# A change to a kernel

A Trainium2 kernel in raw Bass. Each change is traced through the code before it is run; then its result is given, and at the end why.

## The inputs

From the reference program:

~~~python
D_MODEL = 1024
BATCH = 1
SEQ = 256
DEPTH = 2
HEAD_DIM = 64
H_MLA = 8
H_MOBA = 8
MLA_WIDTH = H_MLA * HEAD_DIM
MOBA_WIDTH = H_MOBA * HEAD_DIM
D_MIX = MLA_WIDTH + MOBA_WIDTH
Q_LORA = 256
KV_LORA = 128
NOPE_DIM = 64
ROPE_DIM = 32
V_DIM = HEAD_DIM
QK_DIM = NOPE_DIM + ROPE_DIM
ROPE_THETA = 10000.0
MOBA_BLOCK = 256
MOBA_TOPK = 3
Q_BLOCK = 128
MOBA_Q_CHUNK = 64
N_BUCKETS = 32
REL_MAX_DIST = 4096
EPS = 1e-6
IN_SPLITS = (Q_LORA, KV_LORA, ROPE_DIM, MLA_WIDTH, MOBA_WIDTH, MOBA_WIDTH, MOBA_WIDTH, MOBA_WIDTH)
IN_OFFSETS = (Q_LORA,
              Q_LORA + KV_LORA,
              Q_LORA + KV_LORA + ROPE_DIM,
              Q_LORA + KV_LORA + ROPE_DIM + MLA_WIDTH,
              Q_LORA + KV_LORA + ROPE_DIM + MLA_WIDTH + MOBA_WIDTH,
              Q_LORA + KV_LORA + ROPE_DIM + MLA_WIDTH + 2 * MOBA_WIDTH,
              Q_LORA + KV_LORA + ROPE_DIM + MLA_WIDTH + 3 * MOBA_WIDTH)
GRID_W = 64
BLOCK = 128
NA_HEADS = 8
NA_ROW_K = 8
NA_COL_K = 16
def setup_inputs(seed=0):
    out = dict(first_inputs(seed))
    for name, value in second_inputs(seed + 1).items():
        if name != "x":
            out[name + "_2"] = value
    return out
def setup_inputs(seed=0):
    import zlib
    import numpy as np
    out = dict(_drawn_inputs(seed))
    spreads = {}
    factors = {'norm_g': 4.2,
     'b_ada': 2.977,
     'mla_q_norm_g': 8.0,
     'mla_kv_norm_g': 3.878,
     'mla_q_g': 8.0,
     'mla_k_g': 8.0,
     'moba_q_g': 8.0,
     'moba_k_g': 8.0,
     'sw_sink_2': 21.624,
     'ffn2_post_g_2': 9.765,
     'ffn1_pre_g_2': 6.285,
     'ffn1_post_g_2': 8.0,
     'mix_pre_g_2': 2.815,
     'diff_lambda_k1_2': 7.085,
     'diff_subln_g_2': 4.478,
     'b_gate_2': 5.745,
     'mix_post_g_2': 4.425}
    for name, (base, spread) in spreads.items():
        noise = np.random.default_rng([zlib.crc32(name.encode()), seed]).standard_normal(out[name].shape)
        drawn = base * np.exp(spread * noise) if base else spread * noise
        out[name] = __import__('jax').numpy.asarray(drawn.astype(out[name].dtype))
    for name, factor in factors.items():
        out[name] = (out[name] * factor).astype(out[name].dtype)
    return out
~~~

## The kernel

This version passes the check below. Parts that the changes do not touch are left out, as marked.

~~~python
from contextlib import ExitStack
import numpy as np
import concourse.bass as bass
from concourse import mybir
F = mybir.dt.float32
R = mybir.dt.float32r
I32 = mybir.dt.int32
ALU = mybir.AluOpType
ACT = mybir.ActivationFunctionType
AX = mybir.AxisListType.X
DM = 1024
NL = 2
EPS = 1e-6
NEG = -1e30
D_FF = 2816
# ... lines 16 to 21 stand in the diff
def shape_constants():
    c = np.zeros((128, C_END), np.float32)
    p = np.arange(128)[:, None]
    c[:, C_ID:C_ID + 128] = np.eye(128)
# ... lines 26 to 29 left out
    col, key = p % 64, np.arange(64)[None, :]
    start = np.clip(col - 8, 0, 48)
# ... lines 32 to 49 left out
class Op:
    def __init__(self, eng, fn, after, sem):
        self.eng, self.fn, self.after, self.sem = eng, fn, after, sem
        self.val, self.mark = 0, sem is not None
class Queues:
    def __init__(self):
        self.q = {n: [] for n in ("pe", "act", "dve", "pool", "sp")}
    def put(self, eng, fn, after, sem=None):
        op = Op(eng, fn, [a for a in after if a is not None], sem)
        for a in op.after:
            a.mark = True
        self.q[eng].append(op)
        return op
    def number(self, sems):
        for eng, ops in self.q.items():
            n = 0
            for op in ops:
                if op.sem is None and op.mark:
# ... lines 68 to 70 left out
    def replay(self, eng, e):
        seen = {}
        for op in self.q[eng]:
            for a in op.after:
                sem = a.sem if a.sem is not None else self.sems[a.eng]
# ... lines 76 to 79 left out
            if op.sem is not None:
                ins.then_inc(op.sem, 16)
            elif op.mark:
                ins.then_inc(self.sems[eng], 1)
class Bank:
    def __init__(self, ap):
        self.ap, self.free = ap, []
class Ring:
    def __init__(self, items):
        self.items, self.n = items, 0
    def get(self):
        self.n += 1
        return self.items[(self.n - 1) % len(self.items)]
# ... lines 93 to 99 stand in the diff
    with ctx:
        def sb(name, shape, dt=F, where=ctx):
            return where.enter_context(nc.sbuf_tensor(name, shape, dt))
        def sem(name):
            return ctx.enter_context(nc.semaphore(name))
        banks = [Bank(ctx.enter_context(nc.psum_tensor(f"pb{i}", [128, 512], F))[:, :]) for i in range(8)]
        raw = [sb(f"raw{i}", [128, 1024]) for i in range(NRAW)]
        wh = [sb(f"wh{i}", [128, 1024], R) for i in range(NW)]
        wl = [sb(f"wl{i}", [128, 1024], R) for i in range(NW)]
        xt_h, xt_l = sb("xt_h", [128, 8, 256], R), sb("xt_l", [128, 8, 256], R)
        h = sb("h", [128, 2, DM])
        cst = sb("cst", [128, C_OH])
        rows = sb("rows", [128, 128])
        cols = sb("cols", [128, 128])
# ... lines 114 to 118 left out
        s_aux = {n: sem(f"s_{n}") for n in names}
        scratch = nc.dram_tensor("bias_scratch", (8, 512), F, kind="Internal").ap()
        plan = []
# ... lines 122 to 132 left out
        def _(e):
            q.replay("sp", e)
        @block.scalar
        def _(e):
            q.replay("act", e)
        @block.vector
        def _(e):
# ... lines 140 to 146 left out
def build(nc, d, out, q, plan, recording, banks, raw, wh, wl, xt_h, xt_l, h, cst, rows, cols, bc, st,
          s_raw, s_aux, scratch, sb, ov):
    tag = "r" if recording else ""
    def tile(where, name, shape, dt=F):
        return sb(name + tag, shape, dt, where)
    def mm(o, a, b, start, stop, after=()):
        return q.put("pe", lambda e: e.matmul(o, a, b, start=start, stop=stop), after)
    ident = cst[:, C_ID:C_ID + 128]
    def tr(o, a, after=()):
        n = a.shape[0]
        return q.put("pe", lambda e: e.transpose(o, a, ident[0:n, 0:n]), after)
    def act(o, a, func=ACT.Copy, after=(), **kw):
        return q.put("act", lambda e: e.activation(o, a, func, **kw), after)
    def ts(o, a, s1, s2, op0, op1, after=()):
        if op1 is None:
            return q.put("dve", lambda e: e.tensor_scalar(o, a, s1, None, op0), after)
        return q.put("dve", lambda e: e.tensor_scalar(o, a, s1, s2, op0, op1), after)
    def stt(o, a, s, b, op0, op1, after=()):
        return q.put("dve", lambda e: e.scalar_tensor_tensor(out=o, in0=a, scalar=s, in1=b, op0=op0, op1=op1), after)
    def tt(o, a, b, op, after=(), eng="dve"):
        return q.put(eng, lambda e: e.tensor_tensor(o, a, b, op), after)
    def ttr(o, a, b, scale, init, op0, op1, acc, after=()):
        return q.put("dve", lambda e: e.tensor_tensor_reduce(
            out=o, in0=a, in1=b, scale=scale, scalar=init, op0=op0, op1=op1, accum_out=acc), after)
    def copy(o, a, after=(), eng="dve"):
        return q.put(eng, lambda e: e.tensor_copy(o, a), after)
    def recip(o, a, after=()):
        return q.put("dve", lambda e: e.reciprocal(o, a), after)
    def red(o, a, op, after=()):
        return q.put("dve", lambda e: e.tensor_reduce(o, a, AX, op), after)
    counts = {}
    def dma(eng, o, a, name, after=()):
        s = s_aux[name]
        op = q.put(eng, lambda e: e.dma_start(o, a), after, s)
        counts[name] = counts.get(name, 0) + 16
        op.val = counts[name]
        return op
# ... lines 184 to 187 left out
    last_use = {}
    def view(buf, c):
        kk, n = plan[c][1:3]
        return buf[:, 0:kk * n].rearrange("p (k n) -> p k n", n=n)
    def issue_dmas():
        while state["dma"] < len(plan):
            c = state["dma"]
            if c >= NRAW and released.get(c - NRAW) is None:
                break
            src = plan[c][0]
            dst = view(raw[c % NRAW], c)
            op = q.put("sp", lambda e, dst=dst, src=src: e.dma_start(dst, src),
                       released.get(c - NRAW, ()), s_raw[c % NRAW])
            op.val = 16 * (c // NRAW + 1)
            loaded[c] = op
            state["dma"] += 1
# ... lines 204 to 213 stand in the diff
            free = last_use.get(w - NW)
            hop = act(hi, src, after=[loaded[c], free])
            lop = tt(lo, src, hi.bitcast(F), ALU.subtract, after=[loaded[c], hop, free])
            parts[c] = (hop, lop)
            released[c] = [hop, lop]
            issue_dmas()
    split_no = [0]
    def take(src, kk, n, whole=False):
        if recording:
            w = None if whole else split_no[0]
            split_no[0] += not whole
            plan.append((src, kk, n, whole, w))
            c = len(plan) - 1
            dummy = Op("pe", None, [], None)
            return c, raw[0][:, 0:kk * n].rearrange("p (k n) -> p k n", n=n), None, dummy, dummy
        c = state["take"]
        state["take"] += 1
        issue_splits(c + AHEAD)
        if whole:
            return c, view(raw[c % NRAW], c), None, loaded[c], None
        w = plan[c][4]
        return c, view(wh[w % NW], c), view(wl[w % NW], c), *parts[c]
    def done(c, op):
        if recording:
            return
        if plan[c][3]:
            released[c] = [op]
            issue_dmas()
        else:
            last_use[plan[c][4]] = op
# ... lines 244 to 246 left out
    rot = Ring(banks[4:7])
# ... lines 248 to 250 left out
    def fill():
        pace["credit"] += pace["rate"]
        while pace["credit"] >= 1 and filler:
            pace["credit"] -= 1
            filler.pop(0)()
        if not filler:
            pace["credit"] = 0.0
    def over(chunks):
        pace["rate"], pace["credit"] = len(filler) / chunks, 0.0
# ... lines 260 to 293 stand in the diff
            b = rot.get()
            for j in range(m):
                for t in range(2):
                    o = b.ap[:, j * 256 + t * 128:j * 256 + t * 128 + 128]
                    p = tr(o, src(c + j, t), after=after(c + j, t) + b.free)
            if affine is not None:
                reads = []
                for j in range(m):
                    a, s, ops = affine(c + j)
                    v = tmp.get()
                    m1 = ts(v, b.ap[:, j * 256:j * 256 + 256], a, s, ALU.mult, ALU.add, after=[p] + ops)
# ... lines 305 to 311 stand in the diff
                for j in range(m):
                    hop = act(x.hi[:, c0 + c + j, :], b.ap[:, j * 256:j * 256 + 256], scale=cscale(c + j),
                              after=[p] + x.last)
# ... lines 315 to 321 stand in the diff
                hi, lo = x.hi[:, c0 + c:c0 + c + m, :], x.lo[:, c0 + c:c0 + c + m, :]
# ... lines 323 to 330 stand in the diff
        if a % 768 + n > 768:
            a = (a // 768 + 1) * 768
        stat_no[0] = a + n
        return st[:, a % 768:a % 768 + n]
    halves = cols[:, 126:127]
    def rstd(ss, n, width, after):
        v = stat(n)
        a = ts(v, ss, 1.0 / width, EPS, ALU.mult, ALU.add, after=after)
        r = stat(n)
        return r, tt(r, v, halves.to_broadcast([128, n]) if n > 1 else halves, ALU.pow, after=[a, zc], eng="pool")
    L = range(NL)
    ld_id = dma("act", ident, d["consts"][:, C_ID:C_ID + 128], "id")
    at = 0
    row_of = {}
    for name, n in (("c", 8), ("norm_g", 16), ("b_ada", 48), ("ffn1_pre_g_2", 16), ("mix_pre_g_2", 16),
# ... lines 346 to 349 left out
        if at == 0:
            ld_c = op
        ld_rows = op
        at += n
    ld_cst = dma("act", cst[:, 128:], d["consts"][:, 128:C_OH], "cst")
    ld_x = dma("act", h[:, :, :], d["x"].rearrange("b (t p) n -> p (b t) n", p=128), "x")
# ... lines 356 to 368 left out
    def col(name, j):
        return cols[:, row_of[name] + j:row_of[name] + j + 1]
    zc = q.put("pool", lambda e: e.memset(cols[:, 126:128], -0.5), ())
# ... lines 372 to 374 left out
    b.free = [mk_ccol]
    b1 = ExitStack()
    ov.enter_context(b1)
    th = Ring([tile(b1, f"th{i}", [128, 512]) for i in range(2)])
    th_free = {}
# ... lines 380 to 400 left out
    xn = ob
# ... lines 402 to 411 left out
    dg_free = []
    def ada(l, j):
        wv = d["w_ada"][l].rearrange("(c p) n -> p c n", p=128)
        def one(kq):
            c, hi, lo, hop, lop = take(wv[:, 2 * kq:2 * kq + 2, j * 512:j * 512 + 512], 2, 512)
            lo = hi if lo is None else lo
            for k in range(2):
                kx = 2 * kq + k
# ... lines 420 to 426 left out
        def turn_row():
            b = rot.get()
            for f in range(4):
                p = mm(b.ap[:, f:f + 1], dg[0:2, f * 128:f * 128 + 128], cst[0:2, C_ONE:C_ONE + 1], True, True,
                       after=[mod_of["row"], ld_cst] + b.free)
            dg_free[:] = [p]
            bcol = cols[:, row_of["b_ada"] + l * 24 + j * 4:row_of["b_ada"] + l * 24 + j * 4 + 4]
            mod_of[l, j] = tt(mod[:, l, j * 4:j * 4 + 4], b.ap[:, 0:4], bcol, ALU.add, after=[p, mk_cols])
            b.free = [mod_of[l, j]]
# ... lines 436 to 438 left out
        for l, j in tiles[1:]:
            new = ada(l, j)
            steps[-1:] = [new[0], steps[-1]] + new[1:]
        return steps
# ... lines 443 to 448 stand in the diff
    for t in range(2):
        ld_pos = dma("pool", posi[:, t:t + 1], bass.AP(tensor=d["positions"].tensor, offset=128 * t, ap=[[1, 128], [1, 1]]),
                     "pos")
    posf = stat(2)
    a = copy(posf, posi[:, :], after=[ld_pos])
# ... lines 454 to 459 left out
    for t in range(2):
        a = ts(A0[:, t * 16:t * 16 + 16], cst[:, C_INV:C_INV + 16], posf[:, t:t + 1], None, ALU.mult, None,
# ... lines 462 to 464 left out
    for which in range(2):
        shift = 0.25 if which == 0 else 0.0
        a = ts(A1, A0, 1.0 / TWO_PI, shift, ALU.mult, ALU.add, after=prev)
        a = copy(angi, A1, after=[a])
        a = copy(A1, angi, after=[a])
        a = stt(A2, A1, -P1, A0, ALU.mult, ALU.add, after=[a])
        a = stt(A3, A1, -P2, A2, ALU.mult, ALU.add, after=[a])
        a = stt(A2, A1, -P3, A3, ALU.mult, ALU.add, after=[a])
        a = ts(A3, A2, 2.0 * shift * np.pi, float(np.float32(3.1415925)), ALU.add, ALU.min, after=[a])
        a = ts(ang[:, 5 + which, :], A3, float(np.float32(-3.1415925)), None, ALU.max, None, after=[a])
        prev = [a]
        turns.append(a)
# ... lines 477 to 506 stand in the diff
    def attention(units, o_dst, pbuf, ptbuf, turn_evac):
        line = [(t, i) for t in range(2) for i in range(len(units[t]))]
        n = len(line)
        sums = [stat(8), stat(8)]
        hold, sinks_of = {}, {}
        done_exp = [[], []]
        def scores(k):
            t, i = line[k]
            b = rot.get()
# ... lines 516 to 518 left out
            for j, u in enumerate(pr):
                last = mm(b.ap[:, j * 256:j * 256 + u["nk"]], u["q"], u["k"], True, True, after=u["ready"] + b.free)
            b.free = []
            tops, late = [], []
            for j, u in enumerate(pr):
                nk = u["nk"]
# ... lines 525 to 530 left out
            for u, (s, m, r) in zip(pr, tops):
                sm = sums[t][:, u["si"]:u["si"] + 1]
# ... lines 533 to 541 left out
        def turn(k):
            t, i = line[k]
            pr = units[t][i]
            pb, outs = hold[k]
            b = rot.get()
            pt = ptbuf.get()
            if "combine" in pr[0]:
                srcs = [(pb[:, 0:256], 256)]
            else:
                srcs = [(pb[:, j * 256:j * 256 + 256], pr[j]["nk"]) for j in range(2)]
            for j, (s, nk) in enumerate(srcs):
                for c in range(nk // 128):
                    p = tr(b.ap[:, j * 256 + c * 128:j * 256 + c * 128 + 128], s[:, c * 128:c * 128 + 128],
                           after=outs + b.free)
            pfree[id(pb)] = [p]
            nk, m = srcs[0][1], len(srcs)
            o = pt[:, :].rearrange("p (j n) -> p j n", n=256)[:, 0:m, 0:nk]
            i_ = b.ap[:, :].rearrange("p (j n) -> p j n", n=256)[:, 0:m, 0:nk]
            a = turn_evac(o, i_, [p] + ptfree.get(id(pt), []))
            b.free = [a]
            hold[k] = (pt, a, m, nk)
# ... lines 563 to 593 left out
        return act(o, i, after=after)
    def by_dve(o, i, after):
        return copy(o, i, after=after)
    same_rows = ((0, 2), (1, 3), (4, 6), (5, 7))
    in_turn = ((0, 1), (2, 3), (4, 5), (6, 7))
    def pair(unit, heads):
        return [[[unit(a, t), unit(b, t)] for a, b in heads] for t in range(2)]
    def squares(src, nh, hd, after):
# ... lines 602 to 604 left out
        ss = stat(nh)
        r = red(ss, w.rearrange("p (h d) -> p h d", d=hd), ALU.add, after=[a])
        th_free[id(v)] = [r]
# ... lines 608 to 613 left out
    for l in L:
        ac = tile(b1, f"ac{l}", [128, 8])
        g8 = cols[:, row_of["norm_g"] + l * 8:row_of["norm_g"] + l * 8 + 8]
        mk_a = stt(ac[:, :], mod[:, l, 8:16], 1.0, g8, ALU.add, ALU.mult, after=[mod_of[l, 3], mk_cols])
        if l:
            xready = rows_norm()
        to_xt(lambda c, t: xn[:, t, c * 128:c * 128 + 128], 8, x, 0, lambda c, t: [xready[t]],
              affine=lambda c, ac=ac, l=l: (ac[:, c:c + 1], mod[:, l, c:c + 1], [mk_a]), tmp=xtmp)
        w_in = d["w_in"][l]
        ready = {}
        def evac_to(dst, key, scale=None):
            def f(t, ps, op):
                kw = {} if scale is None else {"scale": scale[t]}
                a = act(dst(t), ps, after=[op], **kw)
# ... lines 628 to 634 stand in the diff
        crd = []
        for t in range(2):
            (s1, a1), (s2, a2) = squares(z0[:, t, 0:256], 1, 256, [ready["z", t]]), squares(
                z0[:, t, 256:384], 1, 128, [ready["z", t]])
            r1, o1 = rstd(s1, 1, 256, [a1])
            r2, o2 = rstd(s2, 1, 128, [a2])
            crd.append((r1, o1, r2, o2))
        for t, (r1, o1, r2, o2) in enumerate(crd):
            n1 = ts(z0[:, t, 0:256], z0[:, t, 0:256], r1, None, ALU.mult, None, after=[o1])
            n2 = ts(z0[:, t, 256:384], z0[:, t, 256:384], r2, None, ALU.mult, None, after=[o2])
            crd[t] = [n1, n2]
        if l == 0:
            b = rot.get()
# ... lines 648 to 656 left out
        def moba_norm(nm, off, t):
            s = qkv[:, t, off:off + 512]
            ss, a = squares(s, 8, 64, [ready[nm, t]])
            r, ro = rstd(ss, 8, 64, [a])
            s3 = s.rearrange("p (h d) -> p h d", d=64)
            return lambda: nb.update({(nm, t): tt(s3, s3, bh(r, 8, 64), ALU.mult, after=[ro])})
        def rope1(v, nh, t, after):
            w = th.get()
            r3 = w[:, 0:nh * 32].rearrange("p (h d) -> p h d", d=32)
            a1 = tt(r3[:, :, 0:16], v[:, :, 16:32], bg(rope[:, t, 32:48], nh), ALU.mult,
                    after=after + [mk_rope] + th_free.get(id(w), []))
            a2 = tt(r3[:, :, 16:32], v[:, :, 0:16], bg(rope[:, t, 48:64], nh), ALU.mult, after=after)
# ... lines 669 to 674 left out
        def mla_q(t):
            got = [ready["q0", t], ready["q1", t]]
# ... lines 677 to 712 left out
        def turn_heads(src, nblk, dst, width, after, war, scale=1.0):
            got = None
            for j in range(0, nblk, 2):
# ... lines 716 to 721 left out
                got = act(dst[0:width, j:j + m, :],
# ... lines 723 to 735 left out
        def evac_silu(off):
            def f(t, ps, op):
                v = th.get()
                a = act(v[:, :], ps, ACT.Tanh, after=[op] + th_free.get(id(v), []), scale=0.5)
                o = stt(sg[:, t, off:off + 512], v[:, :], 1.0, ps, ALU.add, ALU.mult, after=[a])
                th_free[id(v)] = [o]
                ready["g", off, t] = o
                return [o]
            return f
        gemm(x, 0, 8, w_in, 928, 512, evac_to(lambda t: qkv[:, t, 0:512], "qb"))
        to_xt(lambda c, t: z0[:, t, c * 128:c * 128 + 128], 3, xc, 0, lambda c, t: crd[t],
              cscale=lambda c, l=l: col("mla_q_norm_g", 2 * l + c) if c < 2 else col("mla_kv_norm_g", l))
        for f in [moba_norm("qb", 0, t) for t in range(2)]:
            f()
        gemm(x, 0, 8, w_in, 1440, 512, evac_to(lambda t: qkv[:, t, 512:1024], "kb"))
        for f in [moba_norm("kb", 512, t) for t in range(2)]:
            f()
# ... lines 753 to 758 stand in the diff
        kk_ = turn_heads(lambda j, t: qkv[:, t, 512 + j * 128:512 + j * 128 + 128], 4, kt, 128,
                         lambda t: [nb["kb", t]], [mk_gp], scale=gp[:, 2 * l:2 * l + 1])
        vr = [ready["vb", 0], ready["vb", 1]]
        def moba_unit(hh, t):
            rows_ = slice(64 * (hh % 2), 64 * (hh % 2) + 64)
            nk = 128 * (t + 1)
            return {"q": qt[rows_, hh // 2, t * 128:t * 128 + 128], "k": kt[rows_, hh // 2, 0:nk], "nk": nk,
                    "bias": mbias[:, hh, 128 - 128 * t:256], "nscale": -0.125, "ready": [kq, kk_],
                    "bready": [mk_mbias], "dv": 64, "o": hh, "si": hh, "vready": vr,
                    "v": lambda k: qkv[:, k, 1024 + hh * 64:1024 + hh * 64 + 64]}
        filler += attention(pair(moba_unit, same_rows), head_out(512, "moba"), pbuf, ptbuf, by_act)
# ... lines 770 to 788 left out
        kk2 = turn_heads(lambda j, t: mk[:, t, j * 96:j * 96 + 96], 8, kt, 96, lambda t: nm_["k", t], [moba_done, mk_gp],
                         scale=gp[0:96, 2 * l + 1:2 * l + 2])
        kvr = [ready["kv0", 0], ready["kv1", 0], ready["kv0", 1], ready["kv1", 1]]
        def mla_unit(hh, t):
            nk = 128 * (t + 1)
# ... lines 794 to 816 left out
        for j2 in range(2):
            g_cp = act(gate[:, j2 * 512:j2 * 512 + 512], gb[j2].ap[:, :], after=gmm + [o_ready["mla", 1]])
            gb[j2].free = [g_cp]
        to_xt(lambda c, t: ob[:, t, c * 128:c * 128 + 128], 8, x, 0, lambda c, t: [sgo[t]])
        h_new = {}
        def evac_out(n0, l=l):
            def f(t, ps, op):
                v = th.get()
                a = tt(v[:, :], ps, gate[:, n0:n0 + 512], ALU.mult, after=[op, g_cp] + th_free.get(id(v), []))
                o = tt(h[:, t, n0:n0 + 512], h[:, t, n0:n0 + 512], v[:, :], ALU.add, after=[a])
                th_free[id(v)] = [o]
                h_new[t, n0] = o
# ... lines 829 to 835 stand in the diff
    ov.enter_context(b2)
    th = Ring([tile(b2, f"ti{i}", [128, 512]) for i in range(3)])
    th_free.clear()
    ring = [tile(b2, f"ring{i}", [128, DM]) for i in range(2)]
# ... lines 840 to 842 left out
    settled = [h_new[t, n] for t in range(2) for n in (0, 512)] + list(x.last)
    def bcast(name, l, n0, n, phase=None):
        i = ring_no[0] % 2
        ring_no[0] += 1
        a = d[name][l]
        op = dma("pool", ring[i][:, 0:n], bass.AP(tensor=a.tensor, offset=a.offset + n0, ap=[[0, 128], [1, n]]),
# ... lines 849 to 877 stand in the diff
        ss = stat(4)
        got, part = {}, {}
        def evac(n0):
            def f(t, ps, op):
                v = th.get()
                k = 2 * t + n0 // 512
                a = act(v[:, :], ps, ACT.Square, after=[op] + th_free.get(id(v), []), accum_out=ss[:, k:k + 1])
                th_free[id(v)] = [a]
                o = tt(yg[:, t, n0:n0 + 512], ps, g[:, n0:n0 + 512], ALU.mult, after=[op, a, g_op])
                got[t, n0] = (a, o)
                if n0 == 0:
# ... lines 889 to 915 stand in the diff
        sgt = Ring([tile(fx, f"sgt{i}{l}{pre}", [128, 2, 512]) for i in range(2)])
        hid = Ring([tile(fx, f"hid{i}{l}{pre}", [128, 2, 512]) for i in range(2)])
        yg = tile(fx, f"yg{l}{pre}", [128, 2, DM])
        hid_free = {}
        wg, wd = d[w_gu][l], d[w_down][l]
        pend = []
        for j in range(6):
# ... lines 923 to 925 left out
            def ev_gate(t, ps, op, sgv=sgv, s_ok=s_ok, n=n):
                v = th.get()
                a = act(v[:, 0:n], ps, ACT.Tanh, after=[op] + kr[t] + th_free.get(id(v), []),
                        scale=keep[:, 2 + t:3 + t])
                o = stt(sgv[:, t, 0:n], v[:, 0:n], 1.0, ps, ALU.add, ALU.mult, after=[a] + settled)
                th_free[id(v)] = [o]
                s_ok[t] = o
                return [o]
            def ev_up(t, ps, op, sgv=sgv, hv=hv, s_ok=s_ok, h_ok=h_ok, n=n):
                o = stt(hv[:, t, 0:n], ps, keep[:, 4 + t:5 + t], sgv[:, t, 0:n], ALU.mult, ALU.mult,
# ... lines 936 to 942 stand in the diff
            def later(j=j, n=n, hv=hv, h_ok=h_ok):
# ... lines 944 to 958 stand in the diff
        qts = [tile(mx, f"mqt{i}{l}", [128, 4, 256]) for i in range(2)]
        kts = [tile(mx, f"mkt{i}{l}", [128, 4, 256]) for i in range(2)]
        nab = tile(mx, f"nab{l}", [128, 48, 64])
        G = tile(mx, f"G{l}", [128, 48, 64])
        merged = G[:, :, :].rearrange("p a b -> p (a b)")[:, 0:2048].rearrange("p (t n) -> p t n", t=2)
        O = tile(mx, f"O{l}", [128, 2, 512])
        xb = XT(tile(mx, f"xb_h{l}", [128, 4, 256], R), tile(mx, f"xb_l{l}", [128, 4, 256], R))
        xb.last = list(settled)
        pbufs = Ring([tile(mx, f"p2_{i}{l}", [128, 512]) for i in range(3)])
        pts = Ring([tile(mx, f"pt2_{i}{l}", [128, 512]) for i in range(2)])
        w_in = d["w_in_2"][l]
        ready = {}
# ... lines 971 to 976 left out
        def ev(dst, key, src=lambda ps: [ps]):
            def f(t, ps, op):
                for o, i in zip(dst(t), src(ps)):
                    a = act(o, i, after=[op] + kr[t] + ev.war, scale=keep[:, t:t + 1])
                ready[key, t] = a
                return [a]
            return f
        ev.war = list(settled)
        def turn2(src, nblk, dst, after, war):
            got = None
            for j in range(0, nblk, 2):
# ... lines 988 to 993 left out
                got = act(dst[:, j:j + m, :], b.ap[:, 0:m * 256].rearrange("p (c n) -> p c n", n=256),
                          after=[p] + war)
                b.free = [got]
            return got
        o_ready = {}
        def head_out(key):
            def f(t, ps, sums, last, outs):
                rec = stat(8)
                a = recip(rec, sums, after=outs)
                o = tt(O[:, t, :].rearrange("p (h d) -> p h d", d=64), ps.rearrange("p (h d) -> p h d", d=64),
                       bh(rec, 8, 64), ALU.mult, after=[a, last] + xb_turned + settled)
                o_ready[key, t] = [o]
                return [o]
# ... lines 1007 to 1013 stand in the diff
        rb_ = turn2(lambda j, t: A[:, t, 512 + j * 128:512 + j * 128 + 128], 4, kts[0],
                    lambda t: [ready["ka", t]], settled)
        nabh = nab[:, :, :].rearrange("p (h u) w -> p h (u w)", u=6)
        def na_unit(hh, t):
            rw = slice(64 * (hh % 2), 64 * (hh % 2) + 64)
            return {"q": qts[0][rw, hh // 2, t * 128:t * 128 + 128], "k": kts[0][rw, hh // 2, :], "nk": 256,
                    "bias": nabh[:, hh, (2 - 2 * t) * 64:(2 - 2 * t) * 64 + 256], "nscale": -0.125,
                    "ready": [ra, rb_], "bready": [mk_nab], "dv": 64, "o": hh, "si": hh, "vready": [ready["va", 0], ready["va", 1]],
                    "v": lambda k: A[:, k, 1024 + hh * 64:1024 + hh * 64 + 64]}
        filler.extend(attention(pair(na_unit, same_rows), head_out("a"), pbufs, pts, by_act))
        over(6)
        def rope2(v, nh, t, after):
# ... lines 1026 to 1029 left out
            a1 = tt(r3[:, :, 0:32], v[:, :, 32:64], bg(sinb[:, 0:32], nh), ALU.mult,
                    after=after + th_free.get(id(w), []))
            a2 = tt(r3[:, :, 32:64], v[:, :, 0:32], bg(sinb[:, 32:64], nh), ALU.mult, after=after)
# ... lines 1033 to 1036 left out
        def branch(n, o_src, oready):
            out_ = {}
            def turn_o():
                to_xt(lambda c, t: o_src[:, t, c * 128:c * 128 + 128], 4, xb, 0, lambda c, t: oready[t])
            for n0 in (0, 512):
                i, bgt, b_op = bcast("b_gate_2", l, n * DM + n0, 512)
                tg = {}
                def ev_gate(t, ps, op):
# ... lines 1045 to 1048 left out
                    a2 = act(w[:, :], v[:, :], ACT.Tanh, after=[a] + sgt_free.get(id(w), []), scale=0.5)
# ... lines 1050 to 1069 left out
        m_ready = {}
# ... lines 1071 to 1077 left out
        ev.war = o_ready["a", 1] + list(settled)
# ... lines 1079 to 1100 left out
        ro = {}
        def c_rope(nm, off, t):
            ro[nm, t] = [rope2(A[:, t, off:off + 512].rearrange("p (h d) -> p h d", d=64), 8, t, [ready[nm, t]])]
        for i, nm in enumerate(("qc", "kc")):
# ... lines 1105 to 1117 left out
        def combine(pb, outs, sums):
# ... lines 1119 to 1121 left out
            a1 = tt(f, rc[:, 1:2], neg_lam, ALU.mult, after=[a, mk_lam])
            a2 = ts(pb[:, 256:512], pb[:, 256:512], f, None, ALU.mult, None, after=[a1])
# ... lines 1124 to 1133 left out
        def diff_out(t, ps, sums, last, outs):
            v = th.get()
            a = act(v[:, :], ps, ACT.Square, after=[last] + th_free.get(id(v), []))
            ss = stat(4)
            r = red(ss, v[:, :].rearrange("p (h d) -> p h d", d=128), ALU.add, after=[a])
            th_free[id(v)] = [r]
            rr, ro_ = rstd(ss, 4, 128, [r])
            o3 = O[:, t, :].rearrange("p (h d) -> p h d", d=128)
            a = tt(o3, ps.rearrange("p (h d) -> p h d", d=128), bh(rr, 4, 128), ALU.mult,
                   after=[ro_, last] + turned_a)
            o = stt(o3, o3, 1.0 - lam_init, bg(bvec("diff_subln_g_2", l), 4), ALU.mult, ALU.mult, after=[a, ld_bc])
            o_ready["c", t] = [o]
            return [a]
        turned_a = list(xb.last)
        filler.extend(attention([[[diff_unit(hh, 0, t), diff_unit(hh, 1, t)] for hh in range(4)] for t in range(2)],
                                diff_out, pbufs, pts, by_act))
        over(12)
# ... lines 1151 to 1163 stand in the diff
        def f(t, ps, sums, last, outs):
            rec = stat(8)
            a = recip(rec, sums, after=outs)
            o = tt(B[:, t, 0:512].rearrange("p (h d) -> p h d", d=64), ps.rearrange("p (h d) -> p h d", d=64),
                   bh(rec, 8, 64), ALU.mult, after=[a, last])
# ... lines 1169 to 1174 left out
    mk_sink = ts(sk[:, :], bc[:, a0:a0 + 16], -1.0, None, ALU.mult, None, after=[ld_bc] + settled)
    for l in L:
# ... lines 1177 to 1179 left out
        for k, (a_, b_) in enumerate((("diff_lambda_q1_2", "diff_lambda_k1_2"),
                                      ("diff_lambda_q2_2", "diff_lambda_k2_2"))):
            v = th.get()
            a = ttr(v[:, 0:64], bvec(a_, l), bvec(b_, l), 1.0, 0.0, ALU.mult, ALU.add, dots[:, k:k + 1],
                    after=[ld_bc] + settled + th_free.get(id(v), []))
            th_free[id(v)] = [a]
            es.append(a)
        ex = stat(2)
        a = act(ex, dots, ACT.Exp, after=es)
        lam_init = 0.8 - 0.6 * float(np.exp(-0.3 * l))
        f = stat(1)
        a = tt(f, ex[:, 1:2], ex[:, 0:1], ALU.subtract, after=[a])
        lam_ready[l] = ts(lam[:, l:l + 1], f, -lam_init, None, ALU.add, None, after=[a])
    for l in L:
# ... lines 1194 to 1201 stand in the diff
        "ffn1_w_gu_2", "ffn1_w_down_2", "ffn1_post_g_2", "mix_pre_g_2", "w_in_2", "na_rpb_2", "sw_sink_2",
        "diff_lambda_q1_2", "diff_lambda_k1_2", "diff_lambda_q2_2", "diff_lambda_k2_2", "diff_subln_g_2",
        "w_branch_2", "b_gate_2", "w_out_2", "mix_post_g_2", "ffn2_pre_g_2", "ffn2_w_gu_2", "ffn2_w_down_2",
        "ffn2_post_g_2"]
# ... lines 1206 to 1223 left out
~~~

## The check

Each version is built for the chip and then run in the instruction-level simulator with its race detector on. The run must end, and the outputs must be finite and agree with the reference within bounds. A version can fail by a data race, a semaphore race, a deadlock, NaN or inf, wrong values, a read of memory that it has not written, or a refusal by the build. The simulator fills memory that was never written with NaN and refuses most reads of bytes that still belong to an earlier tile.

## Change 1, to the kernel above

~~~diff
--- before.py
+++ after.py
@@ -16,6 +16,7 @@
 NRAW = 6
 NW = 5
 AHEAD = 3
+STAG = 3
 C_ID, C_CAUS, C_SW, C_NA, C_COS, C_SIN, C_INV, C_ZERO, C_ONE, C_OH = (
     0, 128, 384, 768, 832, 960, 1088, 1104, 1360, 1488)
 C_END = C_OH + 512
@@ -93,7 +94,7 @@
 class XT:
     def __init__(self, hi, lo):
         self.hi, self.lo = hi, lo
-        self.ready = {}
+        self.ready = ({}, {})
         self.last = []
 def program(nc, d, out):
     ctx = ExitStack()
@@ -204,10 +205,12 @@
     def issue_splits(upto):
         while state["split"] <= min(upto, len(plan) - 1):
             c = state["split"]
+            w = plan[c][4]
+            if w is not None and w >= NW and w - NW not in last_use:
+                return
             state["split"] += 1
             if plan[c][3]:
                 continue
-            w = plan[c][4]
             size = plan[c][1] * plan[c][2]
             src = raw[c % NRAW][:, 0:size]
             hi, lo = wh[w % NW][:, 0:size], wl[w % NW][:, 0:size]
@@ -260,34 +263,39 @@
     def drain():
         while filler:
             filler.pop(0)()
-    def gemm(x, k0, nk, w, n0, n, evac, mid=None):
+    def gemm(x, k0, nk, w, n0, n, evac, mid=None, head=1, tail=1, between=None):
         wv = w.rearrange("(c p) n -> p c n", p=128)
         pair = gem.get()
         per = 1024 // n
-        last = [None, None]
-        for c0 in range(0, nk, per):
-            kk = min(per, nk - c0)
-            c, hi, lo, hop, lop = take(wv[:, c0:c0 + kk, n0:n0 + n], kk, n)
-            if hi is None or lo is None:
-                lo = hi
+        chunks = [(c0, min(per, nk - c0)) for c0 in range(0, nk, per)]
+        tail = min(tail, len(chunks) - head)
+        groups = [chunks[:head]] + [[c] for c in chunks[head:len(chunks) - tail]] + [chunks[len(chunks) - tail:]]
+        for g, group in enumerate(groups):
+            taken = [take(wv[:, c0:c0 + kk, n0:n0 + n], kk, n) for c0, kk in group]
             for t in range(2):
                 o = pair[t].ap[:, 0:n]
-                for k in range(kk):
-                    first, final = c0 + k == 0, c0 + k == nk - 1
-                    kx = k0 + c0 + k
-                    xh = x.hi[:, kx, t * 128:t * 128 + 128]
-                    xl = x.lo[:, kx, t * 128:t * 128 + 128]
-                    need = list(x.ready[kx]) + [hop, lop] + (pair[t].free if first else [])
-                    mm(o, xh, hi[:, k, :], first, False, need)
-                    mm(o, xh, lo[:, k, :], False, False)
-                    last[t] = mm(o, xl, hi[:, k, :], False, final)
-            done(c, last[1])
-            if mid is not None and c0 == per:
+                for (c0, kk), (c, hi, lo, hop, lop) in zip(group, taken):
+                    lo = hi if lo is None else lo
+                    for k in range(kk):
+                        first, final = c0 + k == 0, c0 + k == nk - 1
+                        kx = k0 + c0 + k
+                        xh = x.hi[:, kx, t * 128:t * 128 + 128]
+                        xl = x.lo[:, kx, t * 128:t * 128 + 128]
+                        need = list(x.ready[t][kx]) + [hop, lop] + (pair[t].free if first else [])
+                        mm(o, xh, hi[:, k, :], first, False, need)
+                        mm(o, xh, lo[:, k, :], False, False)
+                        last = mm(o, xl, hi[:, k, :], False, final)
+                        if final:
+                            x.last = [last]
+                            pair[t].free = evac(t, o, last)
+                if g == 0 and t == 0 and between is not None:
+                    between()
+            for c, *_ in taken:
+                done(c, last)
+            if mid is not None and g == 1:
                 mid()
-            fill()
-        x.last = [last[1]]
-        for t in range(2):
-            pair[t].free = evac(t, pair[t].ap[:, 0:n], last[t])
+            for _ in taken:
+                fill()
     def to_xt(src, nch, x, c0, after, scale=1.0, cscale=None, affine=None, tmp=None):
         for c in range(0, nch, 2):
             m = min(2, nch - c)
@@ -305,7 +313,7 @@
                     hop = act(x.hi[:, c0 + c + j, :], v, after=[m1] + x.last)
                     lop = tt(x.lo[:, c0 + c + j, :], v, x.hi[:, c0 + c + j, :].bitcast(F), ALU.subtract,
                              after=[hop] + x.last)
-                    x.ready[c0 + c + j] = (hop, lop)
+                    x.ready[0][c0 + c + j] = x.ready[1][c0 + c + j] = (hop, lop)
                     reads = [m1]
                 b.free = reads
             elif cscale is not None:
@@ -315,7 +323,7 @@
                 for j in range(m):
                     lop = stt(x.lo[:, c0 + c + j, :], b.ap[:, j * 256:j * 256 + 256], cscale(c + j),
                               x.hi[:, c0 + c + j, :].bitcast(F), ALU.mult, ALU.subtract, after=[hop] + x.last)
-                    x.ready[c0 + c + j] = (hop, lop)
+                    x.ready[0][c0 + c + j] = x.ready[1][c0 + c + j] = (hop, lop)
                 b.free = [lop]
             else:
                 v = b.ap[:, 0:m * 256].rearrange("p (c n) -> p c n", n=256)
@@ -323,8 +331,28 @@
                 hop = act(hi, v, scale=scale, after=[p] + x.last)
                 lop = stt(lo, v, scale, hi.bitcast(F), ALU.mult, ALU.subtract, after=[hop] + x.last)
                 for j in range(m):
-                    x.ready[c0 + c + j] = (hop, lop)
+                    x.ready[0][c0 + c + j] = x.ready[1][c0 + c + j] = (hop, lop)
                 b.free = [lop]
+    def to_xt_rows(src, nch, x, t, after, scale=1.0, cscale=None):
+        for c in range(0, nch, 4):
+            b = rot.get()
+            for j in range(4):
+                p = tr(b.ap[:, j * 128:j * 128 + 128], src(c + j, t), after=after(c + j, t) + b.free)
+            hi, lo = x.hi[:, c:c + 4, t * 128:t * 128 + 128], x.lo[:, c:c + 4, t * 128:t * 128 + 128]
+            if cscale is None:
+                v = b.ap[:, :].rearrange("p (c n) -> p c n", n=128)
+                hop = act(hi, v, scale=scale, after=[p] + x.last)
+                lop = stt(lo, v, scale, hi.bitcast(F), ALU.mult, ALU.subtract, after=[hop] + x.last)
+                for j in range(4):
+                    x.ready[t][c + j] = (hop, lop)
+            else:
+                hops = [act(hi[:, j, :], b.ap[:, j * 128:j * 128 + 128], scale=cscale(c + j), after=[p] + x.last)
+                        for j in range(4)]
+                for j in range(4):
+                    lop = stt(lo[:, j, :], b.ap[:, j * 128:j * 128 + 128], cscale(c + j), hi[:, j, :].bitcast(F),
+                              ALU.mult, ALU.subtract, after=[hops[-1]] + x.last)
+                    x.ready[t][c + j] = (hops[j], lop)
+            b.free = [lop]
     stat_no = [0]
     def stat(n):
         a = stat_no[0]
@@ -443,6 +471,29 @@
     start_steps = ada_all([(0, j) for j in range(4)])
     for s in start_steps[:5]:
         s()
+    b = rot.get()
+    p = tr(b.ap[:, 0:126], rows[0:126, :], after=[ld_id, ld_c, ld_rows] + b.free)
+    mk_cols = copy(cols[:, 8:126], b.ap[:, 8:126], after=[p])
+    b.free = [mk_cols]
+    h_ready = [[ld_x], [ld_x]]
+    def rows_norm():
+        rs = []
+        for t in range(2):
+            ss = stat(1)
+            a = act(xn[:, t, :], h[:, t, :], ACT.Square, after=h_ready[t] + x.last, accum_out=ss)
+            rs.append(rstd(ss, 1, DM, [a]))
+        return [ts(xn[:, t, :], h[:, t, :], r, None, ALU.mult, None, after=[ro]) for t, (r, ro) in enumerate(rs)]
+    for s in start_steps[5:12]:
+        s()
+    xready = rows_norm()
+    cg, gp = tile(b1, "cg", [128, 8]), tile(b1, "gp", [128, 4])
+    one_cg = q.put("pool", lambda e: e.memset(cg[:, :], 1.0), ())
+    for l in L:
+        for j, nm in enumerate(("moba_q_g", "moba_k_g", "mla_q_g", "mla_k_g")):
+            a = d[nm]
+            for r in range(2 if j < 2 else 1):
+                ld_cg = dma("pool", cg[64 * r:64 * r + 64, 4 * l + j:4 * l + j + 1],
+                            bass.AP(tensor=a.tensor, offset=l * a.shape[1], ap=[[1, 64], [1, 1]]), "cg", after=[one_cg])
     relb = tile(b1, "relb", [32, 8])
     ld_rel = dma("pool", relb[:, :], d["rel_bias"], "g")
     ld_oh = dma("act", mq[0:32, 0, 0:512], d["consts"][0:32, C_OH:C_END], "oh")
@@ -477,30 +528,6 @@
     for at, which, sign in ((0, 0, 1.0), (16, 0, 1.0), (32, 1, -1.0), (48, 1, 1.0)):
         v = ang[:, 5 + which, :].rearrange("p (t f) -> p t f", t=2)
         mk_rope = act(rope[:, :, at:at + 16], v, ACT.Sin, after=[turns[which]], scale=sign)
-    cg, gp = tile(b1, "cg", [128, 8]), tile(b1, "gp", [128, 4])
-    one_cg = q.put("pool", lambda e: e.memset(cg[:, :], 1.0), ())
-    for l in L:
-        for j, nm in enumerate(("moba_q_g", "moba_k_g", "mla_q_g", "mla_k_g")):
-            a = d[nm]
-            for r in range(2 if j < 2 else 1):
-                ld_cg = dma("pool", cg[64 * r:64 * r + 64, 4 * l + j:4 * l + j + 1],
-                            bass.AP(tensor=a.tensor, offset=l * a.shape[1], ap=[[1, 64], [1, 1]]), "cg", after=[one_cg])
-    mk_gp = tt(gp[:, :], cg[:, 0:8:2], cg[:, 1:8:2], ALU.mult, after=[ld_cg])
-    b = rot.get()
-    p = tr(b.ap[:, 0:126], rows[0:126, :], after=[ld_id, ld_c, ld_rows] + b.free)
-    mk_cols = copy(cols[:, 8:126], b.ap[:, 8:126], after=[p])
-    b.free = [mk_cols]
-    h_ready = [[ld_x], [ld_x]]
-    def rows_norm():
-        rs = []
-        for t in range(2):
-            ss = stat(1)
-            a = act(xn[:, t, :], h[:, t, :], ACT.Square, after=h_ready[t] + x.last, accum_out=ss)
-            rs.append(rstd(ss, 1, DM, [a]))
-        return [ts(xn[:, t, :], h[:, t, :], r, None, ALU.mult, None, after=[ro]) for t, (r, ro) in enumerate(rs)]
-    for s in start_steps[5:12]:
-        s()
-    xready = rows_norm()
     for s in start_steps[12:]:
         s()
     caus = cst[:, C_CAUS:C_CAUS + 256]
@@ -628,7 +655,7 @@
                 ready[key, t] = a
                 return [a]
             return f
-        dg_free += x.ready[7]
+        dg_free += x.ready[1][7]
         filler.extend(ada_all([(1, 4), (1, 5)] if l else [(0, 4), (0, 5)] + [(1, j) for j in range(4)]))
         over(16)
         gemm(x, 0, 8, w_in, 0, 416, evac_to(lambda t: z0[:, t, :], "z"))
@@ -753,6 +780,7 @@
         gemm(x, 0, 8, w_in, 1952, 512, evac_to(lambda t: qkv[:, t, 1024:1536], "vb"))
         drain()
         if l == 0:
+            mk_gp = tt(gp[:, :], cg[:, 0:8:2], cg[:, 1:8:2], ALU.mult, after=[ld_cg])
             mk_mbias = tt(mbias[:, :, :], gv[:, :, ::-1], caus.unsqueeze(1).to_broadcast([128, 8, 256]), ALU.add,
                           after=[ld_gv, ld_cst])
         kq = turn_heads(lambda j, t: qkv[:, t, j * 128:j * 128 + 128], 4, qt, 128, lambda t: [nb["qb", t]], [])
@@ -829,7 +857,7 @@
                 return [a]
             return f
         for n0 in (0, 512):
-            gemm(x, 0, 8, d["w_out"][l], n0, 512, evac_out(n0))
+            gemm(x, 0, 8, d["w_out"][l], n0, 512, evac_out(n0), tail=STAG if n0 else 1)
         h_ready = [[h_new[t, 0], h_new[t, 512]] for t in range(2)]
     b1.close()
     b2 = ExitStack()
@@ -849,29 +877,33 @@
                  f"ring{i}", after=ring_free[i] + settled)
         return i, ring[i][:, 0:n], op
     def pre_norm(g_name, l, hr):
-        to_xt(lambda c, t: h[:, t, c * 128:c * 128 + 128], 8, x, 0, lambda c, t: hr[t],
-              cscale=lambda c: col(g_name, 8 * l + c))
-        rs = []
-        for t in range(2):
-            ss = stat(2)
-            a = None
-            for n in range(2):
-                v = th.get()
-                a = act(v[:, :], h[:, t, n * 512:n * 512 + 512], ACT.Square,
-                        after=hr[t] + settled + th_free.get(id(v), []), accum_out=ss[:, n:n + 1])
-                th_free[id(v)] = [a]
-            sm = stat(1)
-            a = tt(sm, ss[:, 0:1], ss[:, 1:2], ALU.add, after=[a])
-            rs.append(rstd(sm, 1, DM, [a]))
+        def turn(t):
+            to_xt_rows(lambda c, t: h[:, t, c * 128:c * 128 + 128], 8, x, t, lambda c, t: hr[t],
+                       cscale=lambda c: col(g_name, 8 * l + c))
+        turn(0)
         keep = rkeep.get()
         out_ = []
-        for t in range(2):
-            r, ro = rs[t]
-            a = ts(keep[:, t:t + 1], r, 1.0, None, ALU.mult, None, after=[ro])
-            a1 = ts(keep[:, 2 + t:3 + t], r, 0.5, None, ALU.mult, None, after=[ro])
-            a2 = stt(keep[:, 4 + t:5 + t], r, 0.5, r, ALU.mult, ALU.mult, after=[ro])
-            out_.append([a, a1, a2])
-        return keep, out_
+        def between():
+            turn(1)
+            rs = []
+            for t in range(2):
+                ss = stat(2)
+                a = None
+                for n in range(2):
+                    v = th.get()
+                    a = act(v[:, :], h[:, t, n * 512:n * 512 + 512], ACT.Square,
+                            after=hr[t] + settled + th_free.get(id(v), []), accum_out=ss[:, n:n + 1])
+                    th_free[id(v)] = [a]
+                sm = stat(1)
+                a = tt(sm, ss[:, 0:1], ss[:, 1:2], ALU.add, after=[a])
+                rs.append(rstd(sm, 1, DM, [a]))
+            for t in range(2):
+                r, ro = rs[t]
+                a = ts(keep[:, t:t + 1], r, 1.0, None, ALU.mult, None, after=[ro])
+                a1 = ts(keep[:, 2 + t:3 + t], r, 0.5, None, ALU.mult, None, after=[ro])
+                a2 = stt(keep[:, 4 + t:5 + t], r, 0.5, r, ALU.mult, ALU.mult, after=[ro])
+                out_.append([a, a1, a2])
+        return keep, out_, between
     rkeep = Ring([tile(b2, f"rk{i}", [128, 8]) for i in range(2)])
     def post_norm(yg, g_name, l, factor, hr):
         i, g, g_op = bcast(g_name, l, 0, DM)
@@ -889,27 +921,25 @@
                     m = stat(1)
                     part[t] = (m, ts(m, ss[:, k:k + 1], 1.0 / (DM * factor * factor), EPS / (factor * factor),
                                      ALU.mult, ALU.add, after=[a]))
+                else:
+                    finish(t)
                 ring_free[i] = [o]
                 return [o]
             return f
-        def finish():
-            rs = []
-            for t in range(2):
-                m = stat(1)
-                a = stt(m, ss[:, 2 * t + 1:2 * t + 2], 1.0 / (DM * factor * factor), part[t][0], ALU.mult, ALU.add,
-                        after=[got[t, 512][0], part[t][1]])
-                r = stat(1)
-                rs.append((r, tt(r, m, halves, ALU.pow, after=[a, zc], eng="pool")))
-            out_ = [[], []]
+        out_ = [[], []]
+        def finish(t):
+            m = stat(1)
+            a = stt(m, ss[:, 2 * t + 1:2 * t + 2], 1.0 / (DM * factor * factor), part[t][0], ALU.mult, ALU.add,
+                    after=[got[t, 512][0], part[t][1]])
+            r = stat(1)
+            ro = tt(r, m, halves, ALU.pow, after=[a, zc], eng="pool")
             for n0 in (0, 512):
-                for t in range(2):
-                    v = h[:, t, n0:n0 + 512]
-                    out_[t].append(stt(v, yg[:, t, n0:n0 + 512], rs[t][0], v, ALU.mult, ALU.add,
-                                       after=[rs[t][1], got[t, n0][1]] + hr[t]))
-            return out_
-        return evac, finish
+                v = h[:, t, n0:n0 + 512]
+                out_[t].append(stt(v, yg[:, t, n0:n0 + 512], r, v, ALU.mult, ALU.add,
+                                   after=[ro, got[t, n0][1]] + hr[t]))
+        return evac, out_
     def ffn(l, hr, pre, w_gu, w_down, post):
-        keep, kr = pre_norm(pre, l, hr)
+        keep, kr, between = pre_norm(pre, l, hr)
         fx = ExitStack()
         big = XT(tile(fx, f"big_h{l}{pre}", [128, 22, 256], R), tile(fx, f"big_l{l}{pre}", [128, 22, 256], R))
         big.last = list(settled)
@@ -936,7 +966,10 @@
                         after=[op, s_ok[t]] + kr[t] + hid_free.get(id(hv), []))
                 h_ok[t] = o
                 return [o]
-            gemm(x, 0, 8, wg, j * 512, n, ev_gate)
+            if j == 0:
+                gemm(x, 0, 8, wg, 0, n, ev_gate, head=STAG, between=between)
+            else:
+                gemm(x, 0, 8, wg, j * 512, n, ev_gate)
             gemm(x, 0, 8, wg, D_FF + j * 512, n, ev_up)
             if pend:
                 pend.pop(0)()
@@ -944,15 +977,14 @@
                 to_xt(lambda c, t: hv[:, t, c * 128:c * 128 + 128], n // 128, big, 4 * j, lambda c, t: [h_ok[t]])
                 hid_free[id(hv)] = [q.q["pe"][-1]]
             pend.append(later)
-        evac, finish = post_norm(yg, post, l, 0.5, hr)
+        evac, hn = post_norm(yg, post, l, 0.5, hr)
         filler.append(pend.pop(0))
         for n0 in (0, 512):
-            gemm(big, 0, 22, wd, n0, 512, evac(n0))
-        hn = finish()
+            gemm(big, 0, 22, wd, n0, 512, evac(n0), tail=STAG if n0 else 1)
         fx.close()
         return hn, [big.last[0], hn[0][1], hn[1][1]]
     def mixer(l, hr):
-        keep, kr = pre_norm("mix_pre_g_2", l, hr)
+        keep, kr, between = pre_norm("mix_pre_g_2", l, hr)
         mx = ExitStack()
         A = tile(mx, f"A{l}", [128, 2, 1536])
         B = tile(mx, f"B{l}", [128, 2, 768])
@@ -1007,7 +1039,8 @@
             return f
         xb_turned = []
         for i, nm in enumerate(("qa", "ka", "va")):
-            gemm(x, 0, 8, w_in, i * 512, 512, ev(lambda t, i=i: [A[:, t, i * 512:i * 512 + 512]], nm))
+            gemm(x, 0, 8, w_in, i * 512, 512, ev(lambda t, i=i: [A[:, t, i * 512:i * 512 + 512]], nm),
+                 head=1 if i else STAG, between=None if i else between)
         mask = cst[:, C_NA:C_NA + 64].unsqueeze(1).to_broadcast([128, 48, 64])
         mk_nab = stt(nab[:, :, :], G[:, :, ::-1], 8.0, mask, ALU.mult, ALU.add, after=[g_ld[-1]] + settled)
         ra = turn2(lambda j, t: A[:, t, j * 128:j * 128 + 128], 4, qts[0], lambda t: [ready["qa", t]], settled)
@@ -1151,13 +1184,15 @@
         branch(1, B, [o_ready["b", 0], o_ready["b", 1]])
         drain()
         branch(2, O, [o_ready["c", 0], o_ready["c", 1]])
-        to_xt(lambda c, t: merged[:, t, c * 128:c * 128 + 128], 8, x, 0,
-              lambda c, t: [m_ready[t, 512 * (c // 4)]], scale=0.5)
+        def turn_merged(t):
+            to_xt_rows(lambda c, t: merged[:, t, c * 128:c * 128 + 128], 8, x, t,
+                       lambda c, t: [m_ready[t, 512 * (c // 4)]], scale=0.5)
+        turn_merged(0)
         yg = A[:, :, 0:DM]
-        evac, finish = post_norm(yg, "mix_post_g_2", l, 1.0, hr)
+        evac, hn = post_norm(yg, "mix_post_g_2", l, 1.0, hr)
         for n0 in (0, 512):
-            gemm(x, 0, 8, d["w_out_2"][l], n0, 512, evac(n0))
-        hn = finish()
+            gemm(x, 0, 8, d["w_out_2"][l], n0, 512, evac(n0), tail=STAG if n0 else 1,
+                 head=1 if n0 else STAG, between=None if n0 else lambda: turn_merged(1))
         mx.close()
         return hn, [x.last[0], hn[0][1], hn[1][1]]
     def head_out_b(B, o_ready):
@@ -1194,8 +1229,9 @@
         h_ready, settled = ffn(l, h_ready, "ffn1_pre_g_2", "ffn1_w_gu_2", "ffn1_w_down_2", "ffn1_post_g_2")
         h_ready, settled = mixer(l, h_ready)
         h_ready, settled = ffn(l, h_ready, "ffn2_pre_g_2", "ffn2_w_gu_2", "ffn2_w_down_2", "ffn2_post_g_2")
-    fin = [dma("act", out.rearrange("b (t p) n -> p (b t) n", p=128), h[:, :, :], "out", after=h_ready[0] + h_ready[1])]
-    q.put("act", lambda e: e.wait_ge(s_aux["out"], 16), ())
+    for t in range(2):
+        dma("act", out[0, t * 128:t * 128 + 128, :], h[:, t, :], "out", after=h_ready[t])
+    q.put("act", lambda e: e.wait_ge(s_aux["out"], 32), ())
     b2.close()
 _INS = ["x", "c", "positions", "norm_g", "w_ada", "b_ada", "w_in", "mla_q_norm_g", "mla_w_uq", "mla_kv_norm_g",
         "mla_w_ukv", "mla_q_g", "mla_k_g", "moba_q_g", "moba_k_g", "w_out", "rel_bias", "ffn1_pre_g_2",
~~~

### Trace

1. The diff, in order.
 - `STAG = 3` is added, and `XT.ready` becomes one dict per row half.
 - `issue_splits` returns early when `w - NW not in last_use` (the five `wh`/`wl` slots, six `raw` slots).
 - `gemm` runs chunks in groups, emits each half's evacuation after its final matmul, and gains `between`.
 - `to_xt` fills both dicts. `to_xt_rows` turns one half, four transposes per `rot` bank.
 - The prologue moves `mk_cols`, `rows_norm`, the steps and the `cg` loads up, and `mk_gp` down.
 - `pre_norm` and `post_norm` split by half; `ffn`, `mixer` and `w_out` use `head`/`tail`.
 - The output goes out as two DMAs, with a wait for 32.

2. Groups by hand. For `nk=8, n=512`, `per=2` gives four chunks. With head 1 and tail 1 the groups are [0],[1],[2],[3]. With head 3, `tail=min(1,1)`, giving [0,1,2],[3]. With tail 3 they are [0],[1,2,3]. For `nk=22` with tail 3, 11 chunks give [0], seven singles, then [8,9,10]. One chunk only gives `tail=0` and an empty second group: its loops do nothing and `last` is not read. For n=416, `per` is 2 and the last chunk is still full. `first` and `final` fall once per half, so each bank gets one start and one stop.

3. Are weight slots overwritten while a group holds three chunks? Take w=10,11,12 held. `issue_splits(c + AHEAD)` at the third take aims at w=15, whose slot is that of w=10. `last_use` has no 10 until `done`, so the guard returns with `state["split"]` unmoved. Splits up to w=14 need 5 to 9, all done before the group. Thus all three held chunks have `parts`. After the group `done(c, last)` records the last matmul of t=1, which comes after every t=0 read in the group; the Trainium skill's TensorE page says matmuls start and complete in program order. The slot question closes.

4. Does `loaded[c]` exist at each catch-up split? Splitting c+5 needs `released[c-1]`, set when c-1 was split, or by `done` if it was whole. `gemm` holds no whole chunks. Splits advance in order and call `issue_dmas()` each time. The recording pass and the real pass take in the same order, and `between` takes nothing.

5. Could the new order form a cycle? Each `after` entry is an already created op: `last_use` values are present, `x.ready[1]` is written by `between` before t=1 matmuls are emitted, and evacuations name emitted matmuls. Every wait points back in one global emission order, so queue order plus waits is acyclic.

6. Write-after-read on `x`. `turn(0)` waits on `x.last`, the t=1 final of the preceding gemm. `between` runs after group 0 of t=0; with four chunks no `final` has occurred, so `x.last` still names the old gemm. `turn(1)` writes columns 128 to 255 while t=0 matmuls read 0 to 127: disjoint bytes. At t=1, `need` carries `x.ready[1][kx]`, fresh for all eight kx. In the second group x's chunk 3 also has both entries.

7. `to_xt_rows` banks. Four 128-column fp32 outputs fill 512 columns, exactly one bank. ScalarE reads after `p`; VectorE reads only after `hops[-1]` or `hop`, so the two do not read the bank together. `b.free=[lop]` is the last VectorE reader and follows all the ScalarE ones. For `cscale`, `lop` of j reads `hi` of j, covered by the last hop since the skill calls ScalarE strict FIFO. `x.ready` stores each `lop`. Open accumulations sit in the `gem` pair, away from `rot` banks 4 to 6, so transposes between them do not clear their written bits.

8. Are `kr` and `keep` used before they are filled? `out_` is empty on return; `kr[t]` is indexed only inside evacuation callbacks. The first callback runs at the final chunk of the head gemm, after `between`. Lines 971 to 976 are unseen and nothing printed there indexes `kr`.

9. `post_norm`: `finish(t)` runs in the n0=512 callback, after `got[t, 512]` is set; `part[t]` came from n0=0. Does the early h[:,0] update with tail 3 clobber a reader? Readers are `turn` transposes, their Square passes and hops, all upstream of `keep` and the final matmul. The tail-3 gemms' matmuls read `x` or `big`, not h. `hn[0][1]` and `hn[1][1]` are filled before return, and `hn[1][1]` is the later VectorE op, waiting on the t=1 Square; `settled` still covers the freed tiles.

10. The last `later` of an ffn stays in `filler` and supplies `big.ready` for kx 20 and 21. Its gemm uses `tail=1`, so ten fills precede chunk 10, as in the unmodified schedule. The tail-3 gemm is the second one, when `big` is full.

11. `turn_merged(1)`: `m_ready` is complete after `branch(2,...)`. `yg` overlays A; its first write waits on a matmul issued after all PE reads of A, including attention's.

12. Prologue. `mk_cols` still precedes the later `turn_row` steps. `cg` is allocated earlier, `one_cg` precedes its DMAs, and `mk_gp` waits for the full count of `ld_cg`; its printed readers, both `kk_` and `kk2`, come after it. Could `xn` now overlap angle scratch? `rows_norm` carries no wait on that scratch in either order; the scratch placement is in omitted lines. `dg_free` takes `x.ready[1][7]`, equal to the old tuple after `to_xt`.

13. Output: each DMA waits for both updates of its own half; two increments of 16 meet `wait_ge(..., 32)`, and only the full total is tested. Shapes [128,1024] match.

14. Weighing: no fault was followed to a failure. The riskiest new access is the split into a `wh` slot while three chunks are held, closed by `if w is not None and w >= NW and w - NW not in last_use: return`. Next is the half-write of `x` beside live matmuls, closed by disjoint columns and `x.ready[t]`. Residual risk lies in the moved prologue's omitted lines. The forecast is a pass.

Verdict before the run: it passes the check (chance of passing: 83 in 100).

### Result

The version passed the check.

## Why change 1 passed

A near version failed with a data race:

~~~text
PsumBankConflict: PSUM bank conflict (core 0): DVE READ(pb4) and the earlier Activation READ(pb4) both use PSUM bank 4, partitions 0-31, and nothing orders them: the earlier instruction is Activation instruction #389 and engine DVE is only synchronized with Activation instructions through #386.
Prior Instruction I-2464 : ACT Activation out=[dt.float32r@xt_h_set+768:[[2048, 128], [1, 128]]] in=[dt.float32@pb4_set+384:[[512, 128], [1, 128]], 0, dt.float32@cols_set+75:[[128, 128], [1, 1]], 0] func=ActivationFunctionType.Copy  update:S[s_act]++1
[cut]
~~~

From that version to this one:

~~~diff
--- before.py
+++ after.py
@@ -351,5 +351,5 @@
                 for j in range(4):
                     lop = stt(lo[:, j, :], b.ap[:, j * 128:j * 128 + 128], cscale(c + j), hi[:, j, :].bitcast(F),
-                              ALU.mult, ALU.subtract, after=[hops[j]] + x.last)
+                              ALU.mult, ALU.subtract, after=[hops[-1]] + x.last)
                     x.ready[t][c + j] = (hops[j], lop)
             b.free = [lop]
~~~

The easiest place to break is the per-column branch of `to_xt_rows`. Four ScalarE activations, `hops`, read the four 128-column pieces of one `rot` bank, and four VectorE `stt` ops then read the same bank. Data dependence alone would ask only for `hops[j]`. The printed line asks for `after=[hops[-1]] + x.last`, so no VectorE read starts until the last ScalarE read of that bank is complete.

The near version waited on `hops[j]`. Its message names ACT reading `pb4_set+384`, the fourth piece (3 × 128), and writing `xt_h_set+768`, chunk 3 (3 × 256) of half 0. DVE was synchronized only through Activation #386 while the read was #389. That is three instructions apart, which fits `hops[0]` against `hops[3]`. The DVE op is therefore likely the first `stt`; the visible text names only a DVE READ of `pb4`.

The rule is in the message and in the Trainium skill's PSUM page: two engines may not use one bank and quadrant at once, reads against reads and disjoint columns included. The page reports an error and mostly wrong data on the chip. The older `cscale` branch of `to_xt` was protected by its `after=[hop]`, with `hop` the last of its loop. The near version on a chip: not run.

The trace in hindsight. The forecast was right. Step 7 decided it: it kept ScalarE and VectorE reads of the bank apart by `hops[-1]`, the exact wait the near version lacked.

Step 9 is false in "Readers are `turn` transposes, their Square passes and hops": the hops read `b.ap`, a PSUM bank, and never `h`. Its conclusion stands.

Step 7's "away from `rot` banks 4 to 6" rests on the unprinted definition of `gem`. Step 10 rests on unprinted `over` calls for the filler rate, and steps 8 and 12 leave omitted lines open. The pass settles these doubts for the simulator only: the last `later` ran in time, and the moved prologue raised no race.

To carry over. When one PSUM bank is read in several pieces by ScalarE and then by VectorE, check that the first VectorE read waits on the last ScalarE read of the whole bank, not on the read of its own columns.
